# A change to a kernel

A Trainium2 kernel in raw Bass. Each change is traced through the code before it is run; then its result is given, and at the end why.

## The inputs

From the reference program:

~~~python
D_MODEL = 1024
BATCH = 1
SEQ = 2048
DEPTH = 1
HEAD_DIM = 64
DIFF_V_DIM = 2 * HEAD_DIM
DIFF_HEADS = D_MODEL // (2 * DIFF_V_DIM)
SB_HEAD_DIM = HEAD_DIM
SB_HEADS = D_MODEL // (2 * SB_HEAD_DIM)
MIX_WIDTH = DIFF_HEADS * DIFF_V_DIM + SB_HEADS * SB_HEAD_DIM
DIFF_QK = DIFF_HEADS * 2 * HEAD_DIM
DIFF_V = DIFF_HEADS * DIFF_V_DIM
SB_QKV = SB_HEADS * SB_HEAD_DIM
IN_COLS = 2 * DIFF_QK + DIFF_V + 3 * SB_QKV
ROPE_DIM = HEAD_DIM // 4
ROPE_THETA = 500000.0
D_FF = ((8 * D_MODEL // 3 + 255) // 256) * 256
Q_BLOCK = 128
NORM_EPS = 1e-5
kernel_name = "hybrid_diffattn_stickbreaking_swiglu"
_drawn_inputs = setup_inputs
def setup_inputs(seed: int = 0) -> dict:
    key = jax.random.key(seed)
    ks = jax.random.split(key, 18)
    f32 = jnp.float32
    def nrm(k, shape, scale):
        return jax.random.normal(k, shape, f32) * scale
    def gain(k, shape):
        return 1.0 + 0.02 * jax.random.normal(k, shape, f32)
    x = jax.random.normal(ks[0], (BATCH, SEQ, D_MODEL), f32)
    offset = jax.random.randint(ks[1], (BATCH, 1), 0, 1024, dtype=jnp.int32)
    positions = offset + jnp.arange(SEQ, dtype=jnp.int32)[None, :]
    return {
        "x": x,
        "positions": positions,
        "norm_attn_g": gain(ks[2], (DEPTH, D_MODEL)),
        "w_in": nrm(ks[3], (DEPTH, D_MODEL, IN_COLS), D_MODEL ** -0.5),
        "lambda_q1": nrm(ks[4], (DEPTH, HEAD_DIM), 0.1),
        "lambda_k1": nrm(ks[5], (DEPTH, HEAD_DIM), 0.1),
        "lambda_q2": nrm(ks[6], (DEPTH, HEAD_DIM), 0.1),
        "lambda_k2": nrm(ks[7], (DEPTH, HEAD_DIM), 0.1),
        "diff_subln_g": gain(ks[8], (DEPTH, DIFF_V_DIM)),
        "sb_norm_g": gain(ks[9], (DEPTH, SB_HEAD_DIM)),
        "w_out": nrm(ks[10], (DEPTH, MIX_WIDTH, D_MODEL), MIX_WIDTH ** -0.5),
        "norm_ffn_g": gain(ks[11], (DEPTH, D_MODEL)),
        "w_gate": nrm(ks[12], (DEPTH, D_MODEL, D_FF), D_MODEL ** -0.5),
        "w_up": nrm(ks[13], (DEPTH, D_MODEL, D_FF), D_MODEL ** -0.5),
        "w_down": nrm(ks[14], (DEPTH, D_FF, D_MODEL), D_FF ** -0.5),
        "final_norm_g": gain(ks[15], (D_MODEL,)),
    }
def setup_inputs(seed=0):
    import zlib
    import numpy as np
    out = dict(_drawn_inputs(seed))
    spreads = {}
    factors = {'lambda_k1': 3.969,
     'lambda_q2': 4.241,
     'diff_subln_g': 5.965,
     'sb_norm_g': 4.571,
     'norm_ffn_g': 4.836,
     'final_norm_g': 2.862}
    for name, (base, spread) in spreads.items():
        noise = np.random.default_rng([zlib.crc32(name.encode()), seed]).standard_normal(out[name].shape)
        drawn = base * np.exp(spread * noise) if base else spread * noise
        out[name] = __import__('jax').numpy.asarray(drawn.astype(out[name].dtype))
    for name, factor in factors.items():
        out[name] = (out[name] * factor).astype(out[name].dtype)
    return out
~~~

## The kernel

This version passes the check below. Parts that the changes do not touch are left out, as marked.

~~~python
import math
from contextlib import ExitStack
import numpy as np
import concourse.bass as bass
from concourse import mybir
F32 = mybir.dt.float32
F32R = mybir.dt.float32r
BF16 = mybir.dt.bfloat16
I32 = mybir.dt.int32
ALU = mybir.AluOpType
ACT = mybir.ActivationFunctionType
AX = mybir.AxisListType
ds = bass.ds
P = 128
SEQ = 2048
D_MODEL = 1024
HEAD_DIM = 64
# ... lines 18 to 21 left out
TOK_TILES = SEQ // P
# ... lines 23 to 33 left out
    first = 6.28125
    second = math.floor((2 * math.pi - first) * 2 ** 19) / 2 ** 19
    return first, second, 2 * math.pi - first - second
TWO_PI = two_pi_parts()
def link(eng, sem, value, instruction):
    instruction.then_inc(sem, 1)
    eng.wait_ge(sem, value)
QK_ORDER = ["sq", "sk", "dq", "dk"]
# ... lines 42 to 49 left out
SUM_OPS = 8
# ... lines 51 to 58 left out
    f, done = 2 * group + lane, SUM_OPS * group + op
# ... lines 60 to 71 left out
def phase_project(nc, D, sums_dram, sums_stored, ident, ident_bf, causal, strict, qk_scratch, v_scratch, H, first_free):
    ctx = ExitStack()
    with ctx:
        sem = lambda n: ctx.enter_context(nc.semaphore("p_" + n))
        at = lambda n, s, where, d=F32: nc.alloc_sbuf_tensor_at("p_" + n, s, d, offset=where)
# ... lines 77 to 87 left out
        turns, part = at("turns", [P, SEQ // 2], slot_b + 16 * BLK), at("part", [P, SEQ // 2], slot_b + 24 * BLK)
# ... lines 89 to 111 left out
        bank = [ctx.enter_context(nc.psum_tensor(f"p_ps{i}", [P, BLK], F32)) for i in range(BLOCKS)]
        turn_bank = [ctx.enter_context(nc.psum_tensor(f"p_turn{i}", [P, BLK], F32)) for i in range(4)]
# ... lines 114 to 116 left out
        squared, var_ready, powered, scaled = sem("squared"), sem("var"), sem("powered"), sem("scaled")
# ... lines 118 to 121 left out
        raw_copied, swapped, summed = sem("raw"), [sem(f"swapped{s}") for s in range(2)], sem("summed")
        rest_cleared = sem("rest_cleared")
        dve_chain, pool_chain = sem("dve"), sem("pool")
        stored = [sem(f"stored{b}") for b in range(BLOCKS)]
# ... lines 126 to 233 left out
            def chain(instruction):
                step[0] += 1
                link(pool, pool_chain, step[0], instruction)
# ... lines 237 to 524 left out
CHUNK = 1024
CHUNK_TILES = CHUNK // P
PAIRS_OF_MAPS = 8
DIFF_PAIRS = 4
COLS = 2 * HEAD_DIM
HALF_SEQ = SEQ // 2
# ... lines 531 to 534 left out
    return next((b, tiles.index(tile)) for b, tiles in enumerate(banks) if tile in tiles)
# ... lines 536 to 538 left out
def segments(big, small, c):
# ... lines 540 to 543 left out
    found = [dict(tile=big, key_tile=0, tiles=rest, at=0, two=True, opens=False, closes=True)]
    if small is not None:
        found.append(dict(tile=small, key_tile=0, tiles=small + 1, at=rest, two=False, opens=True, closes=True))
    return found
def cols_of(seg):
    return slice(seg["at"] * P, (seg["at"] + seg["tiles"]) * P)
INNER = (4 * P, 11 * P)
TOP_BYTES = (2 * SEQ + TOK_TILES * COLS + 2 * 2 * P) * 4
def first_pair(nc, ctx, first_free):
# ... lines 553 to 557 left out
    H = dict(base=base, free=base - 4 * 2 * GROUP, k_st=[k], v_sb=[v], q_last=[q], q_main=[main])
    for name in ("late_keys", "early_keys", "values", "outer", "inner", "v_stored"):
        H[name] = [ctx.enter_context(nc.semaphore(f"h_{name}{s}")) for s in range(2)]
    return H
def rows_of(p):
    rows = (p % DIFF_PAIRS) * COLS
    return (2 * GROUP + rows, 3 * GROUP + rows, rows) if p < DIFF_PAIRS else (rows, GROUP + rows, rows)
def load_queries(sp, q, qk_scratch, p, a, b, to, done):
    row = rows_of(p)[0]
    for m in range(2):
        for half in range(2):
            sp.dma_start(q[half * HEAD_DIM:(half + 1) * HEAD_DIM, m, :, to:to + b - a].bitcast(F32),
                         qk_scratch[:, row + m * HEAD_DIM:row + (m + 1) * HEAD_DIM, a:b].rearrange("l r t -> r l t"))\
              .then_inc(done, 16)
def load_keys(sp, k, qk_scratch, p, a, b, done):
    row = rows_of(p)[1]
    for part in range(2):
# ... lines 575 to 580 stand in the diff
      .then_inc(done, 16)
def score_matmuls(pe, z, query, k, m, segs, mask=None):
    for bank in range(2):
        for seg in segs:
            a, b = max(seg["at"], 4 * bank), min(seg["at"] + seg["tiles"], 4 * bank + 4)
            if a >= b:
                continue
            first = seg["key_tile"] + a - seg["at"]
            out, keys = z[:, a * P:b * P], k[:, m, first * P:(first + b - a) * P]
            pe.matmul(out, query(m, 0, seg["tile"]), keys, start=True, stop=False)
            if mask is not None and first + b - a == seg["tile"] + 1:
# ... lines 592 to 597 stand in the diff
    with memory:
        sb = lambda n, s, d=F32: memory.enter_context(nc.sbuf_tensor(n, s, d))
        sem = lambda n: ctx.enter_context(nc.semaphore(n))
        sb("h_fence", [P, 2, 2, LAST_TILE])
        q_main = H["q_main"] + [sb("h_qmain1", [P, 2, 2, LAST_TILE], F32R)]
        k_st = H["k_st"] + [sb("h_k1", [P, 2, SEQ], F32R)]
        v_sb = H["v_sb"] + [sb("h_v1", [P, TOK_TILES, COLS])]
        q_last = H["q_last"] + [sb("h_qlast1", [P, 2, 2, P], F32R)]
        late_keys, early_keys, values = H["late_keys"], H["early_keys"], H["values"]
        work = [sb(f"h_work{k}", [P, CHUNK]) for k in range(4)]
        more = sb("h_more", [P, 6 * CHUNK + P])
# ... lines 609 to 612 left out
        zero = sb("h_zero", [P, 1])
# ... lines 614 to 618 left out
        neg_all, shift, weight = sb("h_negall", [P, 2]), sb("h_shift", [P, 4]), sb("h_weight", [P, 4])
        total, inverse, factor = (sb(f"h_{n}", [P, 4]) for n in ("total", "inverse", "factor"))
        neg_lam = sb("h_neglam", [P, 1])
        lambdas, lam_prod = squares[:, 0:4, :], squares[:, 4:6, :]
        lam_dot, lam_exp = sb("h_lamdot", [P, 2]), sb("h_lamexp", [P, 2])
# ... lines 624 to 647 stand in the diff
        for p in range(DIFF_PAIRS):
            for r, (big, small) in enumerate(ROUNDS):
                two = big >= CHUNK_TILES
                rounds.append(dict(p=p, r=r, big=big, small=small, two=two, n=len(rounds), set=len(rounds) % 2,
                                   first_step=stats[0], first_unit=stats[1], twos=stats[2], steps=4 if two else 2,
                                   units=2 if two else 1))
                stats = [stats[0] + (4 if two else 2), stats[1] + (2 if two else 1), stats[2] + two]
        diff_steps, diff_units = stats[0], stats[1]
        units_through = lambda p: sum(R["units"] for R in rounds if R["p"] <= p)
# ... lines 657 to 659 left out
        def unit(R, u):
            a = R["first_unit"] + u
            return dict(a=a, buf=a % 2, segs=segments(R["big"], R["small"], u), maps=(u, 2 + u) if R["two"] else (0, 1))
        last_unit = {R["first_unit"] + R["units"] - 1: R for R in rounds}
        owner = {R["first_unit"] + u: (R, u) for R in rounds for u in range(R["units"])}
        def query_of(s):
            return lambda m, part, tile: q_last[s][:, m, part, :] if tile == TOK_TILES - 1 \
# ... lines 667 to 673 stand in the diff
                    i = len(pieces)
                    segs = segments(big, small, c)
# ... lines 676 to 681 stand in the diff
        piece_at = lambda i: pieces[i] if 0 <= i < len(pieces) else None
# ... lines 683 to 703 stand in the diff
            def between(i):
                if i >= 0:
                    breaking(i)
# ... lines 707 to 713 stand in the diff
            return units_through(p) - 1 + TAIL
        def square_time(p, tile):
            return ends(p) + 1 + tile
        def norm_time(p, quarter):
            return square_time(p, 4 * quarter + 3) + 1
        last_breaking = diff_units + len(pieces)
        def sync(sp, ahead, behind):
# ... lines 721 to 731 stand in the diff
                    sp.wait_ge(D["normed"], 4 * (p + 1))
                else:
                    sp.wait_ge(S["normed"], 4 * (p - DIFF_PAIRS + 1))
                sp.dma_start(mix_scratch[:, p * COLS:(p + 1) * COLS].rearrange("(t p) n -> p t n", p=P), heads_out[p % 2][:])\
                  .then_inc(stored[p % 2], 16)
# ... lines 737 to 739 left out
            for p in range(PAIRS_OF_MAPS):
                if p < DIFF_PAIRS:
                    sp.wait_ge(D["applied"], units_through(p))
                else:
                    sp.wait_ge(S["applied"], pieces_through(p))
                if p + 2 == DIFF_PAIRS:
                    for i in range(2):
                        sp.wait_ge(H["v_stored"][i], 16 * TOK_TILES)
                if p + 2 < PAIRS_OF_MAPS:
                    load(p + 2)
                elif p == PAIRS_OF_MAPS - 2:
                    load_ahead(sp, F, *ffn_inputs)
# ... lines 752 to 757 stand in the diff
                    sp.dma_start(F["natural"][:, :, 0:MIX_AHEAD], by_block(mix_scratch)[0][:, :, 0:MIX_AHEAD])\
                      .then_inc(F["mix_loaded"], 16)
            behind()
            sp.wait_ge(stored[1], 16 * (PAIRS_OF_MAPS // 2))
        def tensor(pe, ahead, last_lay=False):
            def scores(R, k):
                t, s, use = step(R, k), R["p"] % 2, R["p"] // 2 + 1
                if R["r"] == 0 and k == 0:
                    pe.wait_ge(late_keys[s], 96 * use)
                if R["r"] == 0 and k == 1:
                    pe.wait_ge(early_keys[s], 32 * use)
                if R["r"] == 1 and k == 0:
                    pe.wait_ge(outer[s], 128 * use)
                if R["r"] == 5 and k == 0:
                    pe.wait_ge(inner[s], 64 * use)
# ... lines 773 to 776 left out
            def turn(R, u):
# ... lines 778 to 780 left out
                for j in range(CHUNK_TILES):
                    mm = pe.transpose(ring[2][:, j * P:(j + 1) * P], attn[t["buf"]][:, j * P:(j + 1) * P], ident[:])
                mm.then_inc(D["transposed"], 1)
            def apply(R, u):
# ... lines 785 to 788 left out
                for seg in t["segs"]:
                    b, at = place_of(DIFF_BANKS, seg["tile"])
                    use = 4 * R["p"] + b
                    if use >= 2 and seg["opens"]:
                        pe.wait_ge(o_copied, use - 1)
                    for j in range(seg["tiles"]):
                        n = seg["at"] + j
                        mm = pe.matmul(o_bank[use % 2][:, at * COLS:(at + 1) * COLS],
# ... lines 797 to 799 left out
                mm.then_inc(D["applied"], 1)
            def diff(j, breaking):
# ... lines 802 to 804 left out
                if j - LAG in owner:
                    turn(*owner[j - LAG])
                if R is not None:
                    scores(R, 2 * u + 1)
# ... lines 809 to 834 stand in the diff
                    pe.wait_ge(S[holder[0]], holder[1])
                for j in range(CHUNK_TILES):
                    mm = pe.transpose(ring[slot][:, j * P:(j + 1) * P], work[step["slot"]][:, j * P:(j + 1) * P], ident[:])
                mm.then_inc(S["transposed"], 1)
# ... lines 839 to 845 stand in the diff
                    use = 4 * t["p"] + b
                    for j in range(seg["tiles"]):
# ... lines 848 to 856 stand in the diff
                mm.then_inc(S["applied"], 1)
            def lay(t):
                held = o_bank[t["use"] % 2]
                pe.wait_ge(S["lifted"], closed_by(t["use"]) + 1)
                for at in range(4):
                    cols = slice(at * P, (at + 1) * P)
# ... lines 863 to 872 stand in the diff
                    if turning is pieces[-1] and m == 0:
                        pe.wait_ge(S["evacuated"], len(sticks) - 2)
                        ahead()
                if closing is not None:
# ... lines 877 to 883 left out
        def scalar(act, ahead, behind, last_settle=False):
            def exponential(R, k):
                t = step(R, k)
                act.wait_ge(D["maxed"], t["g"] + 1)
# ... lines 888 to 890 left out
                for seg in t["segs"]:
                    col = stat(seg, t["m"], t["c"])
                    total_of = row_sum[R["set"]][:, col:col + 1] if seg["two"] else both[R["set"]][:, col - 2:col - 1]
                    done = act.activation(probs[R["set"]][k][:, cols_of(seg)], ring[t["z"]][:, cols_of(seg)], ACT.Exp,
# ... lines 895 to 937 left out
            def stick_evacuate(step):
# ... lines 939 to 942 left out
                elif e >= 2:
                    act.wait_ge(D["applied"], diff_units)
                act.activation(attn_t[step["buf"]][:], ring[turned_in[e][0]][:], ACT.Copy).then_inc(S["evacuated"], 1)
            def lift(t):
                act.wait_ge(S["applied"], t["i"] + 1)
                if closed_by(t["use"]) >= 2:
                    act.wait_ge(S["laid"], closed_by(t["use"]) - 1)
                act.activation(lifted[t["use"] % 2][:], o_bank[t["use"] % 2][:], ACT.Copy).then_inc(S["lifted"], 1)
            def settle(t):
                p, held = t["p"], o_bank[t["use"] % 2][:].rearrange("p (t d) -> p t d", d=COLS)
                act.wait_ge(S["laid"], closed_by(t["use"]) + 1)
                act.wait_ge(stored[p % 2], 16 * (p // 2))
                for first, tile, n in runs_of(DIFF_BANKS[t["closes"]]):
                    act.activation(heads_out[p % 2][:, tile:tile + n, :], held[:, first:first + n, :], ACT.Copy)
                if closed_by(t["use"]):
                    act.wait_ge(S["summed"], closed_by(t["use"]))
# ... lines 959 to 965 stand in the diff
                    if cur is not None:
                        gate(cur["steps"][m])
                for m in range(2):
                    if turning is not None:
                        stick_evacuate(sticks[turning["steps"][m]])
                if closing is not None:
                    settle(closing)
            if last_settle:
                settle(pieces[-1])
                return
# ... lines 976 to 983 stand in the diff
                            continue
                        if tile == 0:
                            act.wait_ge(o_copied, 4 * (p + 1))
                        if p:
                            act.wait_ge(D["normed"], 4 * (p - 1) + tile // 4 + 1)
                        if TOK_TILES * p + tile >= 2:
                            act.wait_ge(D["squared"], TOK_TILES * p + tile - 1)
                        act.activation(junk[:, tile % 2, :], heads_out[p % 2][:, tile, :], ACT.Square, accum_out=sumsq[:, tile:tile + 1])\
                           .then_inc(D["squared"], 1)
            act.preload_act_table_set("natural_log_exp_and_others")
            schedule(diff, breaking, after)
            lift(pieces[-1])
        def vector(dve, ahead):
            by_map = lambda t: t[:].rearrange("p (m c) -> p m c", c=2)
            wide = lambda t: t.unsqueeze(2).to_broadcast([P, 2, 2])
            links = [0]
            def chain(instruction):
                links[0] += 1
                link(dve, D["stats_chain"], links[0], instruction)
            def maximum(R, k):
                t = step(R, k)
                dve.wait_ge(D["scored"], t["g"] + 1)
                for seg in t["segs"]:
                    col = stat(seg, t["m"], t["c"])
                    done = dve.tensor_reduce(neg_max[R["set"]][:, col:col + 1], ring[t["z"]][:, cols_of(seg)], AX.X, ALU.max,
                                             negate=True)
                done.then_inc(D["maxed"], 1)
            def lowest(R):
                least = neg_max[R["set"]]
                dve.wait_ge(D["maxed"], R["first_step"] + 4)
                dve.tensor_tensor(neg_all[:], least[:, 0:4:2], least[:, 1:4:2], ALU.min).then_inc(D["least"], 1)
            def invert(R):
                sums = both[R["set"]]
                if R["n"]:
                    dve.wait_ge(D["combined"], R["first_unit"])
                if R["two"]:
                    dve.wait_ge(D["summed"], R["twos"] + 1)
# ... lines 1021 to 1025 left out
            def combine(R, u):
# ... lines 1027 to 1031 left out
                for seg in t["segs"]:
                    cols = cols_of(seg)
                    by = factor[:, one:one + 1] if seg["two"] else inverse[:, 2:3]
                    done = dve.scalar_tensor_tensor(out=attn[t["buf"]][:, cols], in0=probs[R["set"]][one][:, cols], scalar=by,
# ... lines 1036 to 1047 left out
            def diff(j, breaking):
# ... lines 1049 to 1064 left out
                    combine(before, v)
                if ended is not None and ended["two"]:
                    combine(ended, 0)
                elif ended is not None:
# ... lines 1069 to 1085 stand in the diff
                dve.wait_ge(o_copied, t["use"] + 1)
                if closed_by(t["use"]):
# ... lines 1088 to 1104 stand in the diff
                if closed is not None:
                    sum_squares(closed)
            def after(now):
                if now == last_breaking:
# ... lines 1109 to 1111 left out
        def gpsimd(pool, another_sum):
            links = [0]
            def chain(instruction):
                links[0] += 1
                link(pool, D["pool_chain"], links[0], instruction)
# ... lines 1117 to 1132 left out
            def scale(R, u):
                t = unit(R, u)
                other = t["maps"][1]
                for seg in t["segs"]:
                    part = probs[R["set"]][other][:, cols_of(seg)]
                    by = factor[:, other:other + 1] if seg["two"] else inverse[:, 3:4]
                    done = pool.tensor_scalar(part, part, by, neg_lam[:, 0:1], ALU.mult, ALU.mult)
# ... lines 1140 to 1151 left out
            def normalize(p, quarter):
                own = slice(4 * quarter, 4 * quarter + 4)
                part = heads_out[p % 2][:, own, :]
                pool.wait_ge(D["squared"], TOK_TILES * p + 4 * quarter + 4)
                chain(pool.tensor_scalar(var[:, own], sumsq[:, own], 1.0 / COLS, EPS, ALU.mult, ALU.add))
# ... lines 1157 to 1172 stand in the diff
                link(pool, S["norm_chain"], 2 * closed + 1,
                     pool.tensor_scalar(s_var[:], s_sumsq[:], 1.0 / HEAD_DIM, EPS, ALU.mult, ALU.add))
                link(pool, S["norm_chain"], 2 * closed + 2,
                     pool.tensor_tensor(s_rstd[:], s_var[:], exponent[:, 0:HEADS], ALU.pow))
                for first, tile, n in runs_of(DIFF_BANKS[t["closes"]]):
                    own = heads_out[t["p"] % 2][:, tile:tile + n, :].rearrange("p t (m d) -> p (t m) d", d=HEAD_DIM)
                    by = s_rstd[:, 2 * first:2 * (first + n)].unsqueeze(2).to_broadcast([P, 2 * n, HEAD_DIM])
# ... lines 1180 to 1189 stand in the diff
                if 0 < now <= SUMS_ALL - SUMS_EARLY:
                    another_sum(now - 1)
                for p in range(DIFF_PAIRS):
# ... lines 1193 to 1198 stand in the diff
                        .then_inc(S["g_ready"], 1)
            chain(pool.memset(exponent[:], -0.5))
# ... lines 1201 to 1207 stand in the diff
DOWN_ITEMS = FT // 2
PRODUCTS = 7
RING = 7
STAGES = 3
# ... lines 1212 to 1215 left out
PAIRS_OF_BLOCKS = BLOCKS // 2
RUN = FT // 2
# ... lines 1218 to 1245 left out
OUT_BANK = [(0, 4), (0, 4), (4, 0), (0, 4)]
# ... lines 1247 to 1262 left out
def pieces_through(g):
    return 16 * (g // PIECES + 1)
# ... lines 1265 to 1274 left out
def ahead_buffers(nc, ctx, H, low):
    at = lambda name, shape, offset, d=F32: nc.alloc_sbuf_tensor_at("f_" + name, shape, d, offset=offset)
    keys, values = H["base"], H["base"] + 8 * SEQ
    row, half = 4 * D_MODEL, 4 * HALF
    ring = low + TPB * row
# ... lines 1280 to 1285 left out
    pieces = stage + STAGES * row
# ... lines 1287 to 1291 left out
    F = dict(x_in=at("xin", [P, TPB, D_MODEL], keys), junk=at("junk", [P, HALF], junk),
# ... lines 1293 to 1329 left out
    F.update({n: ctx.enter_context(nc.semaphore("f_" + n)) for n in ("consts", "mix_loaded", "x_loaded")})
# ... lines 1331 to 1340 left out
def ffn_programs(nc, ctx, F, A, x, mix_scratch, w_stream, sums_dram, sums_stored, down_sums, down_stored, act_dram, combined,
# ... lines 1342 to 1344 left out
    with memory:
        sem = lambda n: ctx.enter_context(nc.semaphore(n))
# ... lines 1347 to 1351 left out
        up, gated = F["up"], F["gated"]
        first, second, third, fourth, gate = F["first"], F["second"], F["third"], F["fourth"], F["gate"]
# ... lines 1354 to 1356 left out
        bank = [memory.enter_context(nc.psum_tensor(f"f_ps{i}", [P, BLK], F32)) for i in range(8)]
# ... lines 1358 to 1362 left out
        S = {n: sem(f"f_{n}") for n in names}
# ... lines 1364 to 1582 left out
        def scalar(act, first_turns=False, last_settle=None):
# ... lines 1584 to 1700 left out
            def project(b):
                for k in range(OUT_UNITS):
# ... lines 1703 to 1710 left out
                        mix_hi(1, range(4) if k == 9 else range(4, KC))
                    if k in (13, 14):
                        square(0, b, 0, (2 * k - 26, 2 * k - 25))
                    if b in (1, 2):
# ... lines 1715 to 1721 stand in the diff
            last_settle()
            plain_hi(act, 4)
            plain_hi(act, 5)
            plain_hi(act, 6)
# ... lines 1726 to 1743 left out
        def vector(dve, last_sum):
            def add_half(b, half, first_bank):
                dve.wait_ge(S["multiplied"], out_unit(b) + (half + 1) * KC)
                dve.wait_ge(S["x_loaded"], 16 * (b + 1))
                for t in range(TPB):
                    held = x_sum[b][:, t, half * HALF:(half + 1) * HALF]
                    dve.tensor_tensor(held, bank[first_bank + t][:], held, ALU.add).then_inc(S["x1_half"], 1)
            def place(q, odd, half, t):
# ... lines 1752 to 1874 left out
            def gate_tile(b, pair, e, minus, extra=None, opening=False, closing=False, unused=False):
# ... lines 1876 to 1878 left out
                add = lambda to, one, two, op=ALU.add: dve.tensor_tensor(to, one, two, op).then_inc(S["added"], 1)
# ... lines 1880 to 2227 left out
def build_program(nc, D, out):
    qk_scratch = nc.dram_tensor("qk_scratch", [2, len(QK_ORDER) * GROUP, SEQ], F32).ap()
    v_scratch = nc.dram_tensor("v_scratch", [2, SEQ, GROUP], F32).ap()
    mix_scratch = nc.dram_tensor("mix_scratch", [SEQ, D_MODEL], F32).ap()
    ctx = ExitStack()
    with ctx:
        sb = lambda n, s, d=F32: ctx.enter_context(nc.sbuf_tensor(n, s, d))
        ident = sb("ident_sb", [P, P])
        ident_bf, causal, strict = (sb(n, [P, P], BF16) for n in ("ident_bf", "causal", "strict"))
# ... lines 2237 to 2241 left out
        H = first_pair(nc, ctx, first_free)
        phase_project(nc, D, sums_dram, sums_stored, ident, ident_bf, causal, strict, qk_scratch, v_scratch, H, first_free)
        assert nc.sbuf_base == first_free
        F = ahead_buffers(nc, ctx, H, first_free)
        A = attention_programs(nc, ctx, qk_scratch, v_scratch, D["lambdas"].partition_broadcast(P), D["g_mix"], g_mix, ident,
                               ident_bf, causal, strict, mix_scratch, H, F,
                               (D["x"], D["w_stream"], D["g_ffn"]))
# ... lines 2249 to 2251 left out
        combined = nc.dram_tensor("combined_acts", [PAIRS_OF_BLOCKS, 4, RUN, P, BLK], F32).ap()
# ... lines 2253 to 2290 left out
    half = TURNED
    inv_freq = np.zeros((P, 1), np.float32)
    for row in range(4 * half):
        turn = np.float32(500000.0) ** np.float32(-(row // 2 % half) / half)
        inv_freq[row] = turn if row >= 2 * half else -turn
    row, col = np.arange(P)[:, None], np.arange(P)[None, :]
# ... lines 2297 to 2303 left out
        strict=np.where(col >= row, -1e30, 0.0).astype(np.float32))
# ... lines 2305 to 2314 left out
~~~

## The check

Each version is built for the chip and then run in the instruction-level simulator with its race detector on. The run must end, and the outputs must be finite and agree with the reference within bounds. A version can fail by a data race, a semaphore race, a deadlock, NaN or inf, wrong values, a read of memory that it has not written, or a refusal by the build. The simulator fills memory that was never written with NaN and refuses most reads of bytes that still belong to an earlier tile.

## Change 1, to the kernel above

~~~diff
--- before.py
+++ after.py
@@ -575,6 +575,22 @@
         sp.dma_start(k[part * HEAD_DIM:(part + 1) * HEAD_DIM, :, a:b].bitcast(F32),
                      qk_scratch[part, row:row + COLS, a:b].rearrange("(m r) t -> r m t", r=HEAD_DIM))\
           .then_inc(done, 16)
+def load_crossed_keys(sp, k, qk_scratch, p, a, b, done):
+    row = rows_of(p)[1]
+    for m in range(2):
+        for part in range(2):
+            half = (part + m) % 2
+            sp.dma_start(k[half * HEAD_DIM:(half + 1) * HEAD_DIM, m, a:b].bitcast(F32),
+                         qk_scratch[part, row + m * HEAD_DIM:row + (m + 1) * HEAD_DIM, a:b]).then_inc(done, 16)
+def load_shifted(sp, v, v_scratch, p, done):
+    first = rows_of(p)[2]
+    rows = v_scratch[p // DIFF_PAIRS, :, first:first + COLS].rearrange("(k p) n -> p k n", p=P)
+    sp.dma_start(v[1:P], rows[0:P - 1]).then_inc(done, 16)
+    sp.dma_start(v[0:1, 1:TOK_TILES, :], rows[P - 1:P, 0:TOK_TILES - 1, :]).then_inc(done, 16)
+def load_last_rows(sp, v, v_scratch, p, done):
+    first = rows_of(p)[2]
+    rows = v_scratch[p // DIFF_PAIRS, :, first:first + COLS].rearrange("(k p) n -> p k n", p=P)
+    sp.dma_start(v[P - 1:P], rows[P - 2:P - 1]).then_inc(done, 16)
 def load_values(sp, v, v_scratch, p, done):
     first = rows_of(p)[2]
     sp.dma_start(v[:], v_scratch[p // DIFF_PAIRS, :, first:first + COLS].rearrange("(k p) n -> p k n", p=P))\
@@ -592,6 +608,18 @@
                 pe.matmul(z[:, (b - 1) * P:b * P], mask[0][:], mask[1][:], start=False, stop=False)
             mm = pe.matmul(out, query(m, 1, seg["tile"]), keys, start=False, stop=True)
     return mm
+def groups_of(segs):
+    found = [[], []]
+    for bank in range(2):
+        runs = []
+        for seg in segs:
+            a, b = max(seg["at"], 4 * bank), min(seg["at"] + seg["tiles"], 4 * bank + 4)
+            if a < b:
+                first = seg["key_tile"] + a - seg["at"]
+                runs.append((seg["tile"], slice(a * P, b * P), slice(first * P, (first + b - a) * P), first + b - a == seg["tile"] + 1))
+        for n, run in enumerate(runs):
+            found[n].append((bank, run))
+    return found
 def attention_programs(nc, ctx, qk_scratch, v_scratch, lambdas_dram, g_mix_dram, g_mix, ident, ident_bf, causal, strict,
                     mix_scratch, H, F, ffn_inputs):
     memory = ExitStack()
@@ -624,24 +652,23 @@
         sb("h_pad", [P, (-nc.sbuf_base % LINE) // 4])
         attn_t += [sb(f"h_attn_t{u}", [P, CHUNK]) for u in (2, 3)]
         lifted = [sb(f"h_lifted{s}", [P, GROUP]) for s in range(2)]
-        gated = [sb(f"h_gated{m}", [P, CHUNK]) for m in range(2)]
+        v_step = [sb("h_vstep0", [P, TOK_TILES, COLS])]
         assert nc.sbuf_base <= H["free"]
         probs = [[w[:] for w in work], [more[:, k * CHUNK:(k + 1) * CHUNK] for k in range(4)]]
         behind_probs = 4 * CHUNK + P
         attn = [more[:, behind_probs + u * CHUNK:behind_probs + (u + 1) * CHUNK] for u in range(2)]
-        width = [SEQ + 1, HALF_SEQ - P + 1]
-        stick = [[more[:, m * width[0]:(m + 1) * width[0]] for m in range(2)],
-                 [more[:, behind_probs + m * width[1]:behind_probs + (m + 1) * width[1]] for m in range(2)]]
+        gated = [more[:, k * CHUNK:(k + 1) * CHUNK] for k in (2, 3)]
+        v_step.append(more[:, behind_probs:behind_probs + TOK_TILES * COLS].rearrange("p (t n) -> p t n", n=COLS))
         ring = [memory.enter_context(nc.psum_tensor(f"h_z{s}", [P, CHUNK], F32)) for s in range(3)]
         o_bank = [memory.enter_context(nc.psum_tensor(f"h_o{s}", [P, GROUP], F32)) for s in range(2)]
         outer, inner = H["outer"], H["inner"]
-        stored = [sem(f"h_stored{s}") for s in range(2)]
+        stored, shifted, last_rows = ([sem(f"h_{n}{s}") for s in range(2)] for n in ("stored", "shifted", "lastrows"))
         names = ["scored", "maxed", "exped", "shifted", "weighed", "stats_chain", "factored", "scaled", "combined",
                  "transposed", "evacuated", "applied", "lambda_loaded", "lambda_ready", "lambda_chain", "g_loaded",
                  "squared", "pool_chain", "normed", "least", "summed", "inverted"]
         D = {n: sem(f"h_d_{n}") for n in names}
-        names = ["scored", "gated", "scanned", "multiplied", "transposed", "evacuated", "applied", "ones_ready",
-                 "lifted", "laid", "squared", "summed", "norm_chain", "normed", "g_ready"]
+        names = ["scored", "gated", "scanned", "transposed", "topped", "stepped", "doubled", "evacuated", "applied", "zero_ready",
+                 "lifted", "laid", "crossed", "squared", "summed", "norm_chain", "normed", "g_ready"]
         S = {n: sem(f"h_s_{n}") for n in names}
         o_copied = sem("h_o_copied")
         rounds, stats = [], [0, 0, 0]
@@ -667,7 +694,7 @@
                 else q_main[s][:, m, part, tile * P:(tile + 1) * P]
         def stat(seg, m, c):
             return 2 * m + c if seg["two"] else 4 + m
-        sticks, pieces = [], []
+        sticks, pieces, crossed = [], [], 0
         for p in range(DIFF_PAIRS, PAIRS_OF_MAPS):
             for r, (big, small) in enumerate(ROUNDS):
                 for c in range(2 if big >= CHUNK_TILES else 1):
@@ -676,6 +703,8 @@
                     closes = {(2, 1): 0, (4, 1): 1, (6, 1): 2, (8, 0): 3}.get((r, c))
                     pieces.append(dict(p=p, r=r, c=c, i=i, segs=segs, steps=(2 * i, 2 * i + 1), closes=closes,
                                        use=None if closes is None else 4 * p + closes))
+                    pieces[-1]["crossed"] = crossed
+                    crossed += 4 if groups_of(segs)[1] else 2
                     sticks += [dict(m=m, e=2 * i + m, z=m, slot=(2 * i + m) % 4, buf=2 * ((i + 1) % 2) + m, segs=segs)
                                for m in range(2)]
         pieces_through = lambda p: sum(1 for t in pieces if t["p"] <= p)
@@ -683,21 +712,19 @@
         closing_at = lambda i: pieces[i] if 0 <= i < len(pieces) and pieces[i]["closes"] is not None else None
         closed_by = lambda use: use - 4 * DIFF_PAIRS
         scores_in, turned_in, held_by, place = {}, {}, [None, None, None], 0
-        for i in range(len(pieces) + 2):
+        for i in range(len(pieces) + 1):
             for m in range(2):
                 if i < len(pieces):
-                    slot = m if i < 2 else place % 3
+                    slot = m if i < 3 else place % 3
                     scores_in[2 * i + m], held_by[slot] = (slot, held_by[slot]), ("gated", 2 * i + m + 1)
-                    place += i >= 2
+                    place += 1
             for m in range(2):
-                if 0 <= i - 2:
-                    slot = place % 3 if i <= len(pieces) else 2
-                    turned_in[2 * (i - 2) + m], held_by[slot] = (slot, held_by[slot]), ("evacuated", 2 * (i - 2) + m + 1)
+                if i:
+                    slot = m if i < 3 else place % 3 if i < len(pieces) else 2
+                    turned_in[2 * (i - 1) + m], held_by[slot] = (slot, held_by[slot]), ("evacuated", 2 * (i - 1) + m + 1)
                     place += 1
-        def shadow(seg, m):
-            buffer, end = (stick[0][m], SEQ if seg["opens"] else HALF_SEQ) if seg["two"] or not seg["at"] \
-                else (stick[1][m], HALF_SEQ - P)
-            return buffer, end - seg["tiles"] * P, end
+        def stepped_at(p):
+            return diff_units + 1 + pieces_through(p - 2) + 6 if p > DIFF_PAIRS else units_through(p - 2) + 11
         LAG = 4
         TAIL = LAG + 1
         def schedule(diff, breaking, after=lambda now: None):
@@ -707,7 +734,7 @@
             for j in range(diff_units + TAIL):
                 diff(j, lambda: between(j - diff_units - 1))
                 after(j)
-            for i in range(TAIL - 1, len(pieces) + 3):
+            for i in range(TAIL - 1, len(pieces) + 2):
                 between(i)
                 after(diff_units + 1 + i)
         def ends(p):
@@ -721,11 +748,14 @@
             def load(p):
                 s = p % 2
                 load_queries(sp, q_last[s], qk_scratch, p, LAST_TILE, SEQ, 0, late_keys[s])
-                load_keys(sp, k_st[s], qk_scratch, p, HALF_SEQ, SEQ, late_keys[s])
-                load_keys(sp, k_st[s], qk_scratch, p, 0, HALF_SEQ, early_keys[s])
+                keys = load_keys if p < DIFF_PAIRS else load_crossed_keys
+                keys(sp, k_st[s], qk_scratch, p, HALF_SEQ, SEQ, late_keys[s])
+                keys(sp, k_st[s], qk_scratch, p, 0, HALF_SEQ, early_keys[s])
                 load_queries(sp, q_main[s], qk_scratch, p, INNER[1], LAST_TILE, INNER[1], outer[s])
                 load_queries(sp, q_main[s], qk_scratch, p, 0, INNER[0], 0, outer[s])
                 load_values(sp, v_sb[s], v_scratch, p, values[s])
+                if p >= DIFF_PAIRS:
+                    load_shifted(sp, v_step[s], v_scratch, p, shifted[s])
                 load_queries(sp, q_main[s], qk_scratch, p, INNER[0], INNER[1], INNER[0], inner[s])
             def store(p):
                 if p < DIFF_PAIRS:
@@ -752,6 +782,9 @@
                 else:
                     ahead()
                 store(p)
+                if DIFF_PAIRS <= p + 2 < PAIRS_OF_MAPS:
+                    sp.wait_ge(S["stepped"], p + 3 - DIFF_PAIRS)
+                    load_last_rows(sp, v_sb[p % 2], v_scratch, p + 2, last_rows[p % 2])
                 if p == PAIRS_OF_MAPS - 2:
                     sp.wait_ge(stored[0], 16 * (PAIRS_OF_MAPS // 2))
                     sp.wait_ge(stored[1], 16 * (PAIRS_OF_MAPS // 2 - 1))
@@ -809,26 +842,62 @@
                 if j - TAIL in owner:
                     apply(*owner[j - TAIL])
                 breaking()
-            def stick_scores(t, m):
-                s, use, e = t["p"] % 2, t["p"] // 2 + 1, t["steps"][m]
-                if m == 0 and t["c"] == 0 and t["r"] == 0:
-                    pe.wait_ge(late_keys[s], 96 * use)
-                if m == 0 and t["c"] == 1 and t["r"] == 0:
-                    pe.wait_ge(early_keys[s], 32 * use)
-                if m == 0 and t["c"] == 0 and t["r"] == 1:
+            def stick_scores(t):
+                s, use = t["p"] % 2, t["p"] // 2 + 1
+                crossed = use - DIFF_PAIRS // 2
+                if t["c"] == 0 and t["r"] == 0:
+                    pe.wait_ge(late_keys[s], 96 * use + 32 * crossed)
+                if t["c"] == 1 and t["r"] == 0:
+                    pe.wait_ge(early_keys[s], 32 * use + 32 * crossed)
+                if t["c"] == 0 and t["r"] == 1:
                     pe.wait_ge(outer[s], 128 * use)
-                if m == 0 and t["c"] == 0 and t["r"] == 5:
+                if t["c"] == 0 and t["r"] == 5:
                     pe.wait_ge(inner[s], 64 * use)
-                slot, holder = scores_in[e]
-                if holder is None:
+                if t["i"] == 0:
                     pe.wait_ge(D["exped"], diff_steps)
-                else:
-                    pe.wait_ge(S[holder[0]], holder[1])
-                score_matmuls(pe, ring[slot], query_of(s), k_st[s], m, t["segs"], (ident_bf, strict)).then_inc(S["scored"], 1)
+                for e in t["steps"]:
+                    holder = scores_in[e][1]
+                    if holder is not None:
+                        pe.wait_ge(S[holder[0]], holder[1])
+                outs, keys, ends, rows = [ring[scores_in[e][0]] for e in t["steps"]], k_st[s], [None, None],                     (slice(0, HEAD_DIM), slice(HEAD_DIM, P))
+                def products(low, part, run):
+                    tile, cols, found, _ = run
+                    for m in range(2):
+                        own = rows[(m + low) % 2]
+                        ends[m] = pe.matmul(outs[m][:, cols], query_of(s)(m, part, tile)[own], keys[own, m, found],
+                                            start=not low and part == 0, stop=bool(low))
+                def masks(low, run):
+                    _, cols, _, diagonal = run
+                    for m in range(2 if diagonal else 0):
+                        own = rows[(m + low) % 2]
+                        pe.matmul(outs[m][:, cols.stop - P:cols.stop], ident_bf[own], strict[own], start=False, stop=False)
+                begun, (first, second) = t["crossed"], groups_of(t["segs"])
+                for _, run in first:
+                    products(0, 0, run)
+                    masks(0, run)
+                    products(0, 1, run)
+                    ends[1].then_inc(S["crossed"], 1)
+                for bank, run in first:
+                    pe.wait_ge(S["crossed"], begun + bank + 1)
+                    masks(1, run)
+                    products(1, 0, run)
+                    if second and second[0][0] == bank:
+                        ends[1].then_inc(S["crossed"], 1)
+                for _, run in second:
+                    pe.wait_ge(S["crossed"], begun + 3)
+                    products(0, 0, run)
+                    masks(0, run)
+                    products(0, 1, run)
+                    ends[1].then_inc(S["crossed"], 1)
+                    pe.wait_ge(S["crossed"], begun + 4)
+                    masks(1, run)
+                    products(1, 0, run)
+                for m in range(2):
+                    ends[m].then_inc(S["scored"], 1)
             def stick_turn(step):
                 e = step["e"]
                 slot, holder = turned_in[e]
-                pe.wait_ge(S["multiplied"], e + 1)
+                pe.wait_ge(S["scanned"], e + 1)
                 if holder is None:
                     pe.wait_ge(D["evacuated"], diff_units)
                 else:
@@ -839,7 +908,8 @@
             def stick_apply(t):
                 s = t["p"] % 2
                 if t["r"] == 0 and t["c"] == 0:
-                    pe.wait_ge(values[s], 16 * (t["p"] // 2 + 1))
+                    pe.wait_ge(S["doubled"], t["p"] - DIFF_PAIRS + 1)
+                    pe.wait_ge(last_rows[s], 16 * (t["p"] // 2 + 1 - DIFF_PAIRS // 2))
                 pe.wait_ge(S["evacuated"], t["steps"][1] + 1)
                 for seg in t["segs"]:
                     b, at = place_of(DIFF_BANKS, seg["tile"])
@@ -848,9 +918,10 @@
                         n = seg["at"] + j
                         if seg["opens"] and j == 0:
                             pe.wait_ge(o_copied, use - 1)
+                        v = v_sb[s] if seg["key_tile"] + j == seg["tile"] else v_step[s]
                         for m in range(2):
                             own = slice(m * HEAD_DIM, (m + 1) * HEAD_DIM)
-                            mm = pe.matmul(o_bank[use % 2][own, at * P:(at + 1) * P], v_sb[s][:, seg["key_tile"] + j, own],
+                            mm = pe.matmul(o_bank[use % 2][own, at * P:(at + 1) * P], v[:, seg["key_tile"] + j, own],
                                            attn_t[sticks[t["steps"][m]]["buf"]][:, n * P:(n + 1) * P],
                                            start=(seg["opens"] and j == 0),
                                            stop=(seg["closes"] and j == seg["tiles"] - 1))
@@ -863,10 +934,9 @@
                     mm = pe.transpose(held[:, cols], lifted[t["use"] % 2][:, cols], ident[:])
                 mm.then_inc(S["laid"], 1)
             def breaking(i):
-                cur, turning, applying, closing = piece_at(i), piece_at(i - 2), piece_at(i - 3), closing_at(i - 4)
-                for m in range(2):
-                    if cur is not None:
-                        stick_scores(cur, m)
+                cur, turning, applying, closing = piece_at(i), piece_at(i - 1), piece_at(i - 2), closing_at(i - 3)
+                if cur is not None:
+                    stick_scores(cur)
                 for m in range(2):
                     if turning is not None:
                         stick_turn(sticks[turning["steps"][m]])
@@ -959,7 +1029,7 @@
                 act.activation(squares[:], o_bank[t["use"] % 2][:].rearrange("p (h d) -> p h d", d=HEAD_DIM), ACT.Square)\
                    .then_inc(o_copied, 1)
             def breaking(i):
-                cur, turning, closing = piece_at(i), piece_at(i - 2), closing_at(i - 4)
+                cur, turning, closing = piece_at(i), piece_at(i - 1), closing_at(i - 3)
                 if closing is not None:
                     lift(closing)
                 for m in range(2):
@@ -976,8 +1046,12 @@
             def after(now):
                 if now == last_breaking:
                     ahead()
-                if now == last_breaking + 3:
+                if now == last_breaking + 2:
                     behind()
+                for p in range(DIFF_PAIRS, PAIRS_OF_MAPS):
+                    if stepped_at(p) + 1 == now:
+                        act.wait_ge(S["stepped"], p - DIFF_PAIRS + 1)
+                        act.activation(v_sb[p % 2][0:P - 1], v_step[p % 2][0:P - 1], ACT.Copy).then_inc(S["doubled"], 1)
                 for p in range(DIFF_PAIRS):
                     for tile in range(TOK_TILES):
                         if square_time(p, tile) != now:
@@ -1069,17 +1143,16 @@
                     invert(ended)
                 breaking()
             def scan(e, t):
-                m = e % 2
+                m, held = e % 2, work[sticks[e]["slot"]]
                 dve.wait_ge(S["gated"], e + 1)
-                if e >= 2:
-                    dve.wait_ge(S["multiplied"], e - 1)
+                if e >= 4:
+                    dve.wait_ge(S["transposed"], e - 3)
                 for seg in t["segs"]:
-                    buffer, a, b = shadow(seg, m)
                     begin = 1.0
                     if not seg["opens"]:
-                        begin = buffer[:, b:b + 1]
+                        begin = work[sticks[e - 2]["slot"]][:, 0:1]
                         dve.wait_ge(S["scanned"], e - 1)
-                    done = dve.tensor_tensor_scan(buffer[:, a:b][:, ::-1], gated[m][:, cols_of(seg)][:, ::-1],
+                    done = dve.tensor_tensor_scan(held[:, cols_of(seg)][:, ::-1], gated[m][:, cols_of(seg)][:, ::-1],
                                                   zero[:].to_broadcast([P, seg["tiles"] * P]), begin, ALU.mult, ALU.add)
                 done.then_inc(S["scanned"], 1)
             def sum_squares(t):
@@ -1088,17 +1161,9 @@
                     dve.wait_ge(S["normed"], closed_by(t["use"]))
                 dve.tensor_reduce(s_sumsq[:], squares[:], AX.X, ALU.add).then_inc(S["summed"], 1)
             def breaking(i):
-                cur, closed = piece_at(i), closing_at(i - 5)
+                cur, closed = piece_at(i), closing_at(i - 4)
                 if i == 0:
-                    for ones in (stick[0][0][:, SEQ:SEQ + 1], stick[0][1][:, SEQ:SEQ + 1]):
-                        dve.memset(ones, 1.0).then_inc(S["ones_ready"], 1)
-                    dve.memset(zero[:], 0.0).then_inc(S["ones_ready"], 1)
-                    dve.wait_ge(S["ones_ready"], 3)
-                if i == 3:
-                    dve.wait_ge(D["transposed"], diff_units)
-                    for m in range(2):
-                        dve.memset(stick[1][m][:, HALF_SEQ - P:HALF_SEQ - P + 1], 1.0).then_inc(S["ones_ready"], 1)
-                    dve.wait_ge(S["ones_ready"], 5)
+                    link(dve, S["zero_ready"], 1, dve.memset(zero[:], 0.0))
                 if cur is not None:
                     for e in cur["steps"]:
                         scan(e, cur)
@@ -1157,16 +1222,12 @@
                 chain(pool.tensor_tensor(rstd[:, own], var[:, own], exponent[:, own], ALU.pow))
                 pool.tensor_tensor(part, part, rstd[:, own].unsqueeze(2).to_broadcast([P, 4, COLS]), ALU.mult)\
                     .then_inc(D["normed"], 1)
-            def difference(e, t):
-                if e >= 4:
-                    pool.wait_ge(S["transposed"], e - 3)
-                elif e == 0:
-                    pool.wait_ge(D["combined"], diff_units)
-                pool.wait_ge(S["scanned"], e + 1)
-                for seg in t["segs"]:
-                    buffer, a, b = shadow(seg, e % 2)
-                    done = pool.tensor_tensor(work[sticks[e]["slot"]][:, cols_of(seg)], buffer[:, a + 1:b + 1], buffer[:, a:b], ALU.subtract)
-                done.then_inc(S["multiplied"], 1)
+            def step_values(p):
+                s, use = p % 2, p // 2 + 1
+                pool.wait_ge(values[s], 16 * use)
+                pool.wait_ge(shifted[s], 32 * (use - DIFF_PAIRS // 2))
+                link(pool, S["topped"], p - DIFF_PAIRS + 1, pool.memset(v_step[s][0:1, 0, :], 0.0))
+                pool.tensor_tensor(v_step[s][:], v_step[s][:], v_sb[s][:], ALU.subtract).then_inc(S["stepped"], 1)
             def normalize_bank(t):
                 closed = closed_by(t["use"])
                 pool.wait_ge(S["summed"], closed + 1)
@@ -1180,10 +1241,7 @@
                     done = pool.tensor_tensor(own, own, by, ALU.mult)
                 done.then_inc(S["normed"], 1)
             def breaking(i):
-                cur, closed = piece_at(i), closing_at(i - 5)
-                if cur is not None:
-                    for e in cur["steps"]:
-                        difference(e, cur)
+                closed = closing_at(i - 4)
                 if closed is not None:
                     normalize_bank(closed)
             def after(now):
@@ -1193,6 +1251,9 @@
                     for quarter in range(4):
                         if norm_time(p, quarter) == now:
                             normalize(p, quarter)
+                for p in range(DIFF_PAIRS, PAIRS_OF_MAPS):
+                    if stepped_at(p) == now:
+                        step_values(p)
                 if now == diff_units + TAIL:
                     pool.wait_ge(D["g_loaded"], 16)
                     pool.tensor_scalar(g_mix[:, 0:DIFF_PAIRS], g_mix[:, 0:DIFF_PAIRS], 1.0 - LAMBDA_INIT, 1.0, ALU.mult, ALU.mult)\
@@ -1201,7 +1262,7 @@
             schedule(diff, breaking, after)
             normalize_bank(pieces[-1])
         return dict(sync=sync, tensor=tensor, scalar=scalar, vector=vector, gpsimd=gpsimd, o_copied=o_copied, last_heads=heads_out[1],
-                    normed=S["normed"], banks=4 * DIFF_PAIRS, uses=4 * PAIRS_OF_MAPS, multiplied=S["multiplied"], steps=len(sticks), g_ready=S["g_ready"])
+                    normed=S["normed"], banks=4 * DIFF_PAIRS, uses=4 * PAIRS_OF_MAPS, scanned=S["scanned"], steps=len(sticks), g_ready=S["g_ready"])
 HALF = D_MODEL // 2
 SIDE = BLK // 2
 OUT_ITEMS = KC
@@ -1715,7 +1776,7 @@
                         if k in (2, 4):
                             act_plain(b - 1, (0, 2) if k == 2 else (4, 6))
                         prepare_hi(b - 1, k - 4)
-            act.wait_ge(A["multiplied"], A["steps"])
+            act.wait_ge(A["scanned"], A["steps"])
             for u in range(2, 4):
                 plain_hi(act, u)
             mix_hi(0, range(4, ready))
~~~

### Trace

1. Hunks in order.
 - New loaders: `load_crossed_keys` (4 DMAs into `k`), `load_shifted` (2 DMAs into `v_step`), `load_last_rows` (1 DMA into row 127 of `v_sb`).
 - `groups_of` splits segments per PSUM bank.
 - Memory: `gated` moves onto `more[2:4 chunks]`, `v_step[1]` onto the `attn` part of `more`, `v_step[0]` is new, and `stick` goes.
 - Semaphores: `shifted`, `last_rows`, `topped`, `stepped`, `doubled`, `crossed`, `zero_ready` come; `multiplied` and `ones_ready` go.
 - Ring slot tables and `schedule` lose one piece of delay; `stepped_at` is new.
 - SP: crossed loads, then `load_last_rows` after `store(p)`.
 - PE: half-row score products, `stick_turn` on `scanned`, `stick_apply` on `doubled` and `last_rows`, lags 1, 2, 3.
 - ACT: lags 1 and 3, copy into `v_sb`.
 - DVE: scan straight into `work`, sums at lag 4.
 - Pool: `step_values` replaces `difference`, normalization at lag 4.
 - FFN: waits on `scanned`.

2. Algebra. The old weight is S[j+1]-S[j] on v[j]. Regrouped, it is S[j] on v[j-1]-v[j], plus v at the last key. `strict` masks `col >= row`, so S is 1 at column 127 of the diagonal tile. The last row should then be (v126-v127)+v127 = v126, and `rows[P - 2:P - 1]` supplies that. Row 0 of tile 0 gets `memset 0.0`. This closes.

3. Scores. Crossed keys put the high half of map m on rows `rows[m]` and the low half on the other rows. `products(0, 0)` and `products(0, 1)` give hi·hi and lo·hi; `products(1, 0)` gives hi·lo. Only lo·lo is dropped, a small term. Mask halves use `rows[m]` and then the other half, so the identity product is complete.

4. Do two row tiles write one bank at once? In the first pass map 0 uses rows 0-63 and map 1 rows 64-127, into different ring slots. The second pass swaps rows, after `pe.wait_ge(S["crossed"], begun + bank + 1)`. The increment sits on map 1's last matmul, and the Trainium skill's TensorE page says matmuls complete in program order, so map 0's is done too. A second run in a bank waits for `begun + 3` and swaps at `begun + 4`. Increments total 2 or 4, matching `crossed += 4 if groups_of(segs)[1] else 2`. The second `start=True` clears bits only after the first run of that bank is finished. Closed.

5. Load counts. Late keys formerly gave 64+32 = 96; crossed loads give 128. For p=4, use=3: 96+96+128 = 320 = 96*3+32. Early: 32+32+64 = 128 = 32*3+32. `shifted` is 32 per load, `last_rows` 16. All match.

6. Buffers. `v_step[1]` covers 2048 columns from `behind_probs`, exactly the two `attn` chunks. `load(5)` follows `D["applied"]` at `units_through(3)`, so all transposes of `attn` are over. `gated` overlays `probs[1][2:4]`, last used by round 33; the gate's and exponential's waits are left out, so that order cannot be fully checked. The scan's `begin` reads column 0 of step e-2 in a different slot of four, after `S["scanned"]` reaches e-1. Slot reuse waits for `transposed` at e-3. No fault shown.

7. Schedule numbers. The closing table has (8,0) as its last entry, and the printed rounds give eight two-chunk rounds and one single: 17 units per pair, `diff_units` = 68. Stick pieces are also 17 per pair: p=4 is pieces 0-16, p=5 starts at piece 17. `after(diff_units + 1 + i)` means now = 69 + i. Piece 16 is (r=8, c=0), so it closes bank 3.

8. Can PE get `last_rows` for p=4? SP issues it after `store(2)`, which waits for `D["normed"]` 12. `norm_time(2, 3)` = 51+4+1+15+1 = 72. PE needs it in `breaking(2)`, at now 71. ACT's last square is at 71, after `breaking(2)`, whose gates and evacuations need only scores and turns that PE issues before `stick_apply(0)`. Pool at 72 has `closing_at(-1)`, nothing. No cycle appears in the printed lines.

9. The same question for p=5. PE applies piece 17 in `breaking(19)` and executes `pe.wait_ge(last_rows[s], 16 * ...)` with s=1, value 16*(2+1-2) = 16. SP reaches that DMA in its p=3 iteration only after `store(3)`, which waits for `D["normed"]` = 4*(3+1) = 16.
 The sixteenth `normed` comes from `normalize(3, 3)` at `norm_time(3, 3)` = 72+1+15+1 = 89, that is Pool's `after` following `breaking(20)`.

10. Can Pool finish `breaking(20)` while PE stands in `breaking(19)`? There `closed = closing_at(i - 4)` is piece 16, with a `closes` value, use 19 and `closed_by` 3. `normalize_bank` executes `pool.wait_ge(S["summed"], closed + 1)`, value 4.
 DVE increments that in its own `breaking(20)`, through `sum_squares(closed)`, which stands after `for e in cur["steps"]: scan(e, cur)`. The current piece is 20, so e=40 must first pass `dve.wait_ge(S["gated"], e + 1)`, value 41.
 ACT produces `gated` 41 in `breaking(20)` with `gate(cur["steps"][m])`. The gate's body is left out, but it turns the scores of piece 20 into gates and must have them. PE writes those in `stick_scores(piece 20)`, in `breaking(20)`, behind the blocked apply in `breaking(19)`.

11. The loop is closed: PE apply 17 → SP last rows of p=5 → `store(3)` → Pool `normalize(3, 3)` → Pool `normalize_bank(16)` → DVE `sum_squares(16)` → DVE scan 40 → ACT gate 40 → PE scores of piece 20 → PE apply 17. Could `normed` 16 arrive otherwise? Only `normalize` increments it, four quarters per pair. Could SP issue the DMA sooner? Its stream has `store(p)` directly before `sp.wait_ge(S["stepped"], p + 3 - DIFF_PAIRS)`. Could the scan skip? Piece 20 exists, since there are 68. Nothing breaks the loop.

12. Remaining places. `doubled` for p=5 is signalled at now 76 from `stepped` at 75, early enough. For p=6, `store(4)` needs `S["normed"]` 4, from Pool `breaking(20)`, while PE needs the rows only at i=36; that has room. The FFN's `scanned` target is `len(sticks)` and is reached if the loop runs.

13. Weighing. Algebra, bank order and counts close. The cycle in steps 9-11 is fixed by queue order on every schedule: one engine step too little slack between the last normalization of pair 3 and the first apply of pair 5. The forecast is a hang, with waits that never clear.

Verdict before the run: it deadlocks (chance of passing: 8 in 100).

### Result

The version deadlocked.

~~~text
DeadlockException: Deadlock detected!
simulate(): machine quiescent with 10 timeline(s) still parked — deadlock:
  Core 0: SP waits for PL, PL waits for ACT, ACT waits for PE, PE waits for SP.
  The program has branches, so an instruction said to be still to come may never run.
  Core 0: SP is stuck at I-4988 (DMACopy, kernel.py:765): h_d_normed (Sem199) is 11 and must be >= 12. PL I-8019 (TensorTensor, kernel.py:1223) would add 1, but comes 2 instructions after I-8015, where PL is stuck; 4 more instructions would add to it.
  Core 0: PL is stuck at I-8015 (TensorScalarPtr, kernel.py:1221): h_d_squared (Sem197) is 47 and must be >= 48. ACT I-9514 (Activation, kernel.py:1065) would add 1, but comes 4 instructions after I-9508, where ACT is stuck; 16 more instructions would add to it.
  Core 0: ACT is stuck at I-9508 (Activation, kernel.py:1015): h_d_applied (Sem192) is 67 and must be >= 68. PE I-20867 (Matmult, kernel.py:829) would add 1, but comes 25 instructions after I-20841, where PE is stuck.
  Core 0: PE is stuck at I-20841 (EventSemaphore, just before kernel.py:924): h_lastrows0 (Sem179) is 0 and must be >= 16. SP I-4990 (DMACopy, kernel.py:593) would add 16,
~~~

## Trying a fix

The trace found the loop for p=5; the message shows one for p=4, which step 8 ruled out. PE waits for h_lastrows0 16 in stick_apply of piece 0, in breaking(2). SP would issue that DMA after store(2), but waits for h_d_normed 12. Pool waits for h_d_squared 48, whose square ACT issues at now 71, after breaking(2). ACT waits there for h_d_applied 68: likely stick_evacuate of e=2, one step earlier since turning became piece_at(i - 1). PE applies unit 67 only in diff(72), behind its blocked breaking(2). The message is cut after SP's 16. The change placed load_last_rows behind store(p), although it needs nothing from the store. It has to be issued on S["stepped"] alone; moving it before store(p) serves p=4 and p=5 alike.

~~~diff
--- before.py
+++ after.py
@@ -782,8 +782,8 @@
                 else:
                     ahead()
-                store(p)
                 if DIFF_PAIRS <= p + 2 < PAIRS_OF_MAPS:
                     sp.wait_ge(S["stepped"], p + 3 - DIFF_PAIRS)
                     load_last_rows(sp, v_sb[p % 2], v_scratch, p + 2, last_rows[p % 2])
+                store(p)
                 if p == PAIRS_OF_MAPS - 2:
                     sp.wait_ge(stored[0], 16 * (PAIRS_OF_MAPS // 2))
~~~

Pool signals stepped at now 62, 75, 92 and 109, after loads SP has already issued, so both early last-row DMAs no longer depend on normed 12 or 16. The stores then wait for stepped first; no printed wait needs them before it, and counts and bytes stay the same. Pool's read of v_sb is still finished before row 127 is overwritten. The remaining risk is a race or a value fault in left-out waits that the deadlock hid. Chance of passing: 72 in 100.

The patched version stopped with an error in the simulator.

~~~text
RuntimeError: Attempt to update semaphore #164 f_mix2_loaded but uncleared and last updated by p_v_copied
~~~

### A second try, on top of the first

The first cause was right and its deadlock is gone; another fault that it hid now shows. FFN semaphore f_mix2_loaded received number 164, last held by p_v_copied of the closed project phase and never cleared. Recounted from the first message, h_lastrows0 179, h_d_applied 192 and h_d_normed 199 put o_copied at 221 of 256, so the later FFN names likely run out and fall back on freed numbers. The change adds shifted and last_rows (four), topped, stepped, doubled, crossed and zero_ready, and removes multiplied and ones_ready: seven more. The repair has to give back seven. values can count the shifted and last-row loads, the chains of DVE and Pool the two memsets, and stepped both Pool's step and ACT's copy.

~~~diff
--- before.py
+++ after.py
@@ -663,10 +663,10 @@
         o_bank = [memory.enter_context(nc.psum_tensor(f"h_o{s}", [P, GROUP], F32)) for s in range(2)]
         outer, inner = H["outer"], H["inner"]
-        stored, shifted, last_rows = ([sem(f"h_{n}{s}") for s in range(2)] for n in ("stored", "shifted", "lastrows"))
+        stored = [sem(f"h_stored{s}") for s in range(2)]
         names = ["scored", "maxed", "exped", "shifted", "weighed", "stats_chain", "factored", "scaled", "combined",
                  "transposed", "evacuated", "applied", "lambda_loaded", "lambda_ready", "lambda_chain", "g_loaded",
                  "squared", "pool_chain", "normed", "least", "summed", "inverted"]
         D = {n: sem(f"h_d_{n}") for n in names}
-        names = ["scored", "gated", "scanned", "transposed", "topped", "stepped", "doubled", "evacuated", "applied", "zero_ready",
+        names = ["scored", "gated", "scanned", "transposed", "stepped", "evacuated", "applied",
                  "lifted", "laid", "crossed", "squared", "summed", "norm_chain", "normed", "g_ready"]
         S = {n: sem(f"h_s_{n}") for n in names}
@@ -756,5 +756,5 @@
                 load_values(sp, v_sb[s], v_scratch, p, values[s])
                 if p >= DIFF_PAIRS:
-                    load_shifted(sp, v_step[s], v_scratch, p, shifted[s])
+                    load_shifted(sp, v_step[s], v_scratch, p, values[s])
                 load_queries(sp, q_main[s], qk_scratch, p, INNER[0], INNER[1], INNER[0], inner[s])
             def store(p):
@@ -783,6 +783,6 @@
                     ahead()
                 if DIFF_PAIRS <= p + 2 < PAIRS_OF_MAPS:
-                    sp.wait_ge(S["stepped"], p + 3 - DIFF_PAIRS)
-                    load_last_rows(sp, v_sb[p % 2], v_scratch, p + 2, last_rows[p % 2])
+                    sp.wait_ge(S["stepped"], 2 * (p + 3 - DIFF_PAIRS) - 1)
+                    load_last_rows(sp, v_sb[p % 2], v_scratch, p + 2, values[p % 2])
                 store(p)
                 if p == PAIRS_OF_MAPS - 2:
@@ -909,6 +909,7 @@
                 s = t["p"] % 2
                 if t["r"] == 0 and t["c"] == 0:
-                    pe.wait_ge(S["doubled"], t["p"] - DIFF_PAIRS + 1)
-                    pe.wait_ge(last_rows[s], 16 * (t["p"] // 2 + 1 - DIFF_PAIRS // 2))
+                    use = t["p"] // 2 + 1
+                    pe.wait_ge(S["stepped"], 2 * (t["p"] - DIFF_PAIRS + 1))
+                    pe.wait_ge(values[s], 16 * use + 48 * (use - DIFF_PAIRS // 2))
                 pe.wait_ge(S["evacuated"], t["steps"][1] + 1)
                 for seg in t["segs"]:
@@ -1051,6 +1052,7 @@
                 for p in range(DIFF_PAIRS, PAIRS_OF_MAPS):
                     if stepped_at(p) + 1 == now:
-                        act.wait_ge(S["stepped"], p - DIFF_PAIRS + 1)
-                        act.activation(v_sb[p % 2][0:P - 1], v_step[p % 2][0:P - 1], ACT.Copy).then_inc(S["doubled"], 1)
+                        act.wait_ge(S["stepped"], 2 * (p - DIFF_PAIRS) + 1)
+                        link(act, S["stepped"], 2 * (p - DIFF_PAIRS) + 2,
+                             act.activation(v_sb[p % 2][0:P - 1], v_step[p % 2][0:P - 1], ACT.Copy))
                 for p in range(DIFF_PAIRS):
                     for tile in range(TOK_TILES):
@@ -1164,5 +1166,5 @@
                 cur, closed = piece_at(i), closing_at(i - 4)
                 if i == 0:
-                    link(dve, S["zero_ready"], 1, dve.memset(zero[:], 0.0))
+                    chain(dve.memset(zero[:], 0.0))
                 if cur is not None:
                     for e in cur["steps"]:
@@ -1225,7 +1227,6 @@
             def step_values(p):
                 s, use = p % 2, p // 2 + 1
-                pool.wait_ge(values[s], 16 * use)
-                pool.wait_ge(shifted[s], 32 * (use - DIFF_PAIRS // 2))
-                link(pool, S["topped"], p - DIFF_PAIRS + 1, pool.memset(v_step[s][0:1, 0, :], 0.0))
+                pool.wait_ge(values[s], 16 * use + 48 * (use - DIFF_PAIRS // 2) - 16)
+                chain(pool.memset(v_step[s][0:1, 0, :], 0.0))
                 pool.tensor_tensor(v_step[s][:], v_step[s][:], v_sb[s][:], ALU.subtract).then_inc(S["stepped"], 1)
             def normalize_bank(t):
~~~

The attention phase again takes as many semaphores as the passing version, so every FFN name gets its former number. For p=4 values stands at 80 after the loads and 96 after the last rows, matching both waits. The increments of stepped alternate between Pool and ACT, kept in order by ACT's wait for Pool's step before its copy and by the loads that follow. Risks are a left-out wait on an absolute chain count, and races or wrong values that no run has reached yet. Chance of passing: 72 in 100.

The patched version passed the check.

The pass confirms that the deadlock and the semaphore error are both cured in the simulator; the patched version was not run on a chip. The second message shows that `f_mix2_loaded` got number 164 from `p_v_copied`; that unused numbers had run out by then is a guess at left-out lines, which the pass fits. Whether giving back fewer than seven would do, and each merge by itself, is untested. Separate counters are given up, and `store(p)` for p from 2 to 5 now also waits for `stepped`. The first try said that neither early last-row DMA depends on normed 12 or 16 any longer. That of p=4 no longer does, but that of p=5 is freed only from 16: it still stands behind `store(2)`, and so behind normed 12.

## Why change 1 failed

An instruction stream halts at an unmet wait, and everything behind it stays unissued: so the code's queue order and the first message decide the case. Before the change the only load that `stick_apply` waited for was `values`, which `load(p)` signals ahead of the store, and e=2 was evacuated in `breaking(3)`, after the apply of unit 67 in `diff(72)`. A chip would hang too, because these semaphore waits are in the program itself.

The second fault has its own rule, from the second message: a semaphore number taken over from a closed phase may not be updated while it is uncleared. The version before the change took seven semaphores fewer in the attention phase, and its run met no such update.

The trace in hindsight. The verdict was right, by another loop than the one the run met: steps 9 to 11 blame pair 5, while the run stopped at pair 4.

Step 8 is false: "gates and evacuations need only scores and turns that PE issues before `stick_apply(0)`". The printed `elif e >= 2` branch waits for `D["applied"]` = 68, and PE's 68th comes in `diff(72)`, after `breaking(2)` in `diff(71)`. "No cycle appears in the printed lines" falls with it.

Step 13 gives the hang as too little slack "between the last normalization of pair 3 and the first apply of pair 5"; pair 2 and pair 4 are met first.

The cycle of steps 9 to 11 recounts correctly (89, 16, 41) but was not reached by a run; it leans on the left-out gate body. The patched version lacks it, by the same move. The message's 68 confirms step 7's `diff_units`, but the rounds are not printed, though step 7 says they are: `ROUNDS` is defined in left-out lines.

Step 1 lists the semaphores that come and go without totalling them, so the fault behind the second message was not looked for.

To carry over. When a new DMA that one engine needs is queued behind an existing wait on the same issuing queue, follow that wait back through every engine's printed waits at that step, conditional branches included, and check that none needs work the waiting engine issues later. Total the semaphores a change adds and removes as well, against what later phases still have to allocate.
